# A change to a kernel

A Trainium2 kernel in raw Bass. Each change is traced through the code before it is run; then its result is given, and at the end why.

## The inputs

From the reference program:

~~~python
D_MODEL = 2048
BATCH = 1
SEQ = 256
DEPTH = 1
POOL_WIDTH = D_MODEL // 2
POOL_WINDOWS = (2, 4, 8, 16)
POOL_GROUP = POOL_WIDTH // len(POOL_WINDOWS)
LRU_WIDTH = D_MODEL // 2
LRU_HEADS = 8
LRU_HEAD_DIM = LRU_WIDTH // LRU_HEADS
CONV_WIDTH = 4
LRU_C = 8.0
MIX_WIDTH = POOL_WIDTH + LRU_WIDTH
IN_PROJ_WIDTH = POOL_WIDTH + 2 * LRU_WIDTH
PEER_HEADS = 8
PEER_N_KEYS = 128
PEER_N_EXPERTS = PEER_N_KEYS * PEER_N_KEYS
PEER_D_KEY = 256
PEER_HALF = PEER_D_KEY // 2
PEER_TOPK = 16
PEER_CHUNK = 128
EPS = 1e-6
CHUNK = 64
Q_BLOCK = 128
SB_HEADS = 8
SB_HEAD_DIM = 128
D_SB = SB_HEADS * SB_HEAD_DIM
D_CONV = D_MODEL // 2
CONV_WIDTH_2 = 31
D_FF = 4 * D_MODEL
IN_SPLITS = (D_SB, D_SB, D_SB, D_CONV, D_CONV, D_MODEL, D_MODEL)
D_IN = sum(IN_SPLITS)
_drawn_inputs = setup_inputs
def setup_inputs(seed=0):
    out = dict(first_inputs(seed))
    for name, value in second_inputs(seed + 1).items():
        if name != "x":
            out[name + "_2"] = value
    return out
def setup_inputs(seed=0):
    import zlib
    import numpy as np
    out = dict(_drawn_inputs(seed))
    spreads = {}
    factors = {'pool_b': 3.428,
     'gate_a_b': 22.026,
     'gate_x_b': 21.4,
     'g_pre_mix_2': 3.081,
     'g_conv_ln_2': 46.533,
     'b_conv_ln_2': 44.447,
     'g_post_mix_2': 10.321,
     'g_pre_mlp_2': 32.573,
     'g_post_mlp_2': 62.31,
     'b_in_2': 4.02,
     'b_dw_2': 5.443}
    for name, (base, spread) in spreads.items():
        noise = np.random.default_rng([zlib.crc32(name.encode()), seed]).standard_normal(out[name].shape)
        drawn = base * np.exp(spread * noise) if base else spread * noise
        out[name] = __import__('jax').numpy.asarray(drawn.astype(out[name].dtype))
    for name, factor in factors.items():
        out[name] = (out[name] * factor).astype(out[name].dtype)
    return out
~~~

## The kernel

This version passes the check below. Parts that the changes do not touch are left out, as marked.

~~~python
from contextlib import ExitStack
import concourse.bass as bass
from concourse import mybir
from concourse.alu_op_type import AluOpType as ALU
F32 = mybir.dt.float32
F32R = mybir.dt.float32r
U32 = mybir.dt.uint32
ACT = mybir.ActivationFunctionType
AX = mybir.AxisListType
T = 256
NRAW = 3
NW = 5
# ... lines 13 to 17 left out
COL0 = {}
NCOL = 0
for _n, _c in COLS:
    COL0[_n] = NCOL
    NCOL += _c
CI, CTRI, CONE, CIOTA, CRC, CEND = 0, 128, 256, 384, 512, 576
class Engine:
    def __init__(self, sem):
        self.sem, self.n, self.ops, self.waited = sem, 0, [], {}
    def wait(self, *tokens):
        for sem, value in tokens:
            if self.waited.get(sem.name, 0) < value:
                self.waited[sem.name] = value
                self.ops.append(lambda e, sem=sem, value=value: e.wait_ge(sem, value))
    def __call__(self, fn, *tokens):
# ... lines 33 to 35 left out
        self.ops.append(lambda e: fn(e).then_inc(sem, 1))
        return (self.sem, self.n)
    def dma(self, fn, sem, count, *tokens):
        self.wait(*tokens)
        self.ops.append(lambda e: fn(e).then_inc(sem, 16))
        return (sem, 16 * count)
# ... lines 42 to 44 left out
class Ring:
    def __init__(self, bufs):
        self.bufs, self.free, self.at = bufs, [[] for _ in bufs], -1
    def next(self):
        self.at = (self.at + 1) % len(self.bufs)
        return self.at
def build(nc, ins, out):
    ctx = ExitStack()
    with ctx:
        def sb(name, shape, dt=F32):
            return ctx.enter_context(nc.sbuf_tensor(name, shape, dt))
# ... lines 56 to 69 left out
        X = sb("X", [128, 16, T])
        zb = region(32768, "zb_mem",
                    [("ZB", [128, 16, 512], F32R)],
                    [("zb_pad0", [128, 16, T], F32), ("S1", [128, 8, T], F32), ("W1", [128, 8, T], F32)],
                    [("stage0", [128, 8, 16, 16], F32), ("stage1", [128, 8, 16, 16], F32),
                     ("oneA0", [128, 8, 128], F32), ("oneA1", [128, 8, 128], F32),
                     ("IJG", [128, 3, T], F32), ("TS", [128, 2, 128], F32), ("TP", [128, 2, 128], U32),
                     ("sel", [128, 3, 2, 128], F32)],
                    [("qkv", [128, 4, 3, T], F32), ("VT", [128, 4, T], F32), ("zs0", [128, 2, 384], F32),
                     ("zs1", [128, 2, 384], F32), ("sp0", [128, 2, 384], F32), ("sp1", [128, 2, 384], F32),
                     ("mask", [128, 384], F32), ("neg", [128, 384], F32)])
        ry = region(16384, "y_mem",
                    [("Y", [128, 16, T], F32)],
                    [("poolw", [128, 4, 2, 256], F32), ("gaw", [128, 8, 128], F32), ("gxw", [128, 8, 128], F32)],
                    [("y_pad1", [128, 8, T], F32), ("upa", [128, 2, 272], F32), ("upb", [128, 2, 272], F32)],
                    [("y_pad0", [128, 8, T], F32), ("keys", [128, 16, 128], F32)],
                    [("O", [128, 8, T], F32), ("CV", [128, 8, T], F32)])
        rr = region(39 * 1024, "rr_mem",
                    [("XC", [128, 8, T], F32), ("rg", [128, 8, T], F32), ("ig", [128, 8, T], F32),
                     ("gl", [128, 8, T], F32), ("XL0", [128, 260], F32), ("XL1", [128, 260], F32),
# ... lines 90 to 96 stand in the diff
                     ("cd0", [128, 16, 16], F32), ("cd1", [128, 16, 16], F32), ("tpa", [128, 2, 128], U32),
                     ("tpf", [128, 2, 128], F32), ("sm", [128, 4, 16], F32)],
                    [("rr_pad4", [128, 16, T], F32), ("oneB0", [128, 8, 128], F32), ("oneB1", [128, 8, 128], F32)],
                    [("U1", [128, 16, T], F32), ("U2", [128, 16, T], F32)],
                    [("SGS", [128, 16, T], F32), ("SGC", [128, 16, T], F32),
                     ("UC0", [128, 288], F32), ("UC1", [128, 288], F32), ("UC2", [128, 288], F32),
                     ("UC3", [128, 288], F32), ("UC4", [128, 288], F32)])
        con = sb("con", [128, CEND])
        col = sb("col", [128, NCOL])
# ... lines 106 to 112 stand in the diff
        tS = Ring([sb(f"tS{i}", [128, T]) for i in range(4)])
        tQ = Ring([sb(f"tQ{i}", [128, T]) for i in range(2)])
        GB = Ring([ctx.enter_context(nc.psum_tensor(f"G{i}", [128, 512], F32)) for i in range(4)])
        MB = Ring([ctx.enter_context(nc.psum_tensor(f"M{i}", [128, 512], F32)) for i in range(4)])
        scr = nc.dram_tensor("g_scratch", [8, 128, T * 16], F32, kind="Internal").ap()
        ident, tri, ones, iota = (con[:, c:c + 128] for c in (CI, CTRI, CONE, CIOTA))
        iota16 = con[:, CIOTA:CIOTA + 16]
        ZB, Y = zb["ZB"], ry["Y"]
        def C(name, i=0):
            return col[:, COL0[name] + i:COL0[name] + i + 1]
        PE, A, D, P = (Engine(sem(n)) for n in ("s_pe", "s_act", "s_dve", "s_pool"))
        SP = Engine(sem("s_sp"))
        s_raw = [sem(f"s_raw{i}") for i in range(NRAW)]
        s_in = {n: sem(f"s_{n}") for n in ("con", "col", "mask", "poolw", "gaw", "gxw", "keys")}
        s_x = [sem(f"s_x{i}") for i in range(4)]
        s_st = [sem("s_st0"), sem("s_st1")]
        s_gc, s_out = sem("s_gc"), sem("s_out")
        def tt(o, a, b, op):
            return lambda e: e.tensor_tensor(o, a, b, op)
# ... lines 132 to 135 left out
        def stt(o, a, s, b, op0, op1):
            return lambda e: e.scalar_tensor_tensor(out=o, in0=a, scalar=s, in1=b, op0=op0, op1=op1)
        def act(o, i, f, **k):
            return lambda e: e.activation(o, i, f, **k)
        def mm(o, l, r, start, stop):
            return lambda e: e.matmul(o, l, r, start=start, stop=stop, skip_group_check=True)
# ... lines 142 to 147 left out
        ld = {}
        xcut = (0, 2, 6, 11, 16)
        ldx = []
# ... lines 151 to 160 left out
        units = []
# ... lines 162 to 165 left out
        def unit2(w, m, Z, evac, order=((0, range(8)), (1, range(8))), kbase=0):
            hs = []
            for n, (kh, kks) in enumerate(order):
                hs.append((w[m, kbase + kh], Z, kh, list(kks), 0, n == 0, n == 1))
            unit(hs, evac)
        ready_a, ready_b = [[] for _ in range(16)], [[] for _ in range(16)]
        mm_half = {}
        w_tok = {}
        def prep(h):
# ... lines 175 to 177 left out
            src = halves[h][0]
            ld_tok = SP.dma(lambda e: e.dma_start(raw[r][:, :], src), s_raw[r], h // NRAW + 1,
                            *(w_tok[h - NRAW] if h >= NRAW else []))
            free = [mm_half[h - NW]] if h >= NW else []
            rw = raw[r][:, :].rearrange("p (k n) -> p k n", k=8)
            a = A(act(hi[w][:, :, :], rw, ACT.Copy), ld_tok, *free)
            c = pool_share(h // 2)
            toks = [a]
            if c < 8:
                toks.append(D(tt(lo[w][:, 0:8 - c, :], rw[:, 0:8 - c, :], hi[w][:, 0:8 - c, :].bitcast(F32), ALU.subtract), a))
            if c:
# ... lines 189 to 195 stand in the diff
            for h in range(a, b):
                _, Z, kh, kks, bk, start, stop = halves[h]
                if bk not in banks:
                    banks[bk] = GB.next()
                g = banks[bk]
                G = GB.bufs[g]
                PE.wait(*w_tok[h])
                if start:
                    PE.wait(*GB.free[g])
                ready = ready_a if Z is ZA else ready_b
                w = h % NW
                for n, kk in enumerate(kks):
                    k = 8 * kh + kk
                    PE.wait(*ready[k])
                    f = many(mm(G[:, 0:512], hi[w][:, kk, :], Z[:, k, :], start and n == 0, False),
                             mm(G[:, 0:256], lo[w][:, kk, :], Z[:, k, 0:256], False, stop and n == 7))
                    if n < 7:
# ... lines 213 to 218 stand in the diff
            i = tA.next()
            k = {} if scale is None else {"scale": scale}
            return i, A(act(tA.bufs[i][:, :], G[:, 256:512], ACT.Copy, **k), tok, *tA.free[i])
        def join(bank, i, a, dst, *tokens):
            G, g, tok = bank
            d = D(tt(dst, G[:, 0:256], tA.bufs[i][:, :], ALU.add), a, *tokens)
# ... lines 225 to 227 left out
        def join_s(bank, i, a):
            j = tS.next()
            return j, join(bank, i, a, tS.bufs[j][:, :], *tS.free[j])
        def split(Z, ready, k, src, scale, *tokens):
            if scale is None:
                a = A(act(Z[:, k, 0:256], src, ACT.Copy), *tokens)
                d = D(tt(Z[:, k, 256:512], src, Z[:, k, 0:256].bitcast(F32), ALU.subtract), a)
            else:
                a = A(act(Z[:, k, 0:256], src, ACT.Copy, scale=scale), *tokens)
                d = D(stt(Z[:, k, 256:512], src, scale, Z[:, k, 0:256].bitcast(F32), ALU.mult, ALU.subtract), a)
            ready[k] = [a, d]
            return d
        acc_free = [[], []]
        acc_tok = [None, None]
        def add_square(n, first, src, *tokens):
            if first:
                acc_tok[n] = A(act(acc[n][:, :], src, ACT.Square), *tokens, *acc_free[n])
                return acc_tok[n]
            q = tQ.next()
            t = A(act(tQ.bufs[q][:, :], src, ACT.Square), *tokens, *tQ.free[q])
            acc_tok[n] = P(tt(acc[n][:, :], acc[n][:, :], tQ.bufs[q][:, :], ALU.add), t, acc_tok[n])
            tQ.free[q] = [acc_tok[n]]
            return t
        def mean_of(src, *tokens):
            m = MB.next()
            t = PE(mm(MB.bufs[m][:, 0:256], ones, src, True, True), *tokens, *MB.free[m], ld["con"])
            return m, t
        def rstd(n, dst, count, *tokens):
            m, t = mean_of(acc[n][:, :], acc_tok[n])
            acc_free[n] = [t]
# ... lines 258 to 264 stand in the diff
        rtok = {}
        XC, rg, ig, gl, S1, W1 = (rr[n] if n in rr else zb[n] for n in ("XC", "rg", "ig", "gl", "S1", "W1"))
        XL = Ring([rr["XL0"], rr["XL1"]])
        UPr = Ring(UP)
        pad_tok = [P(lambda e, b=b: e.memset(b[:, 0:3], 0.0)) for b in (rr["XL0"], rr["XL1"])]
        upad = [P(lambda e, b=b: e.memset(b[:, :, 0:16], 0.0)) for b in UP]
        def start_x():
            for i in range(4):
                for k in range(xcut[i], xcut[i + 1]):
                    split(ZA, ready_a, k, X[:, k, :], C("g1", k), ldx[i], ld["col"])
# ... lines 275 to 281 left out
        def first_norm():
            rtok["R1"] = rstd(0, R1[:, :], 2048)
        at(post, 1, first_norm)
        hold[0] = 2
        sg_tok, xc_tok, gl_tok = {}, {}, {}
        def evac_lru_x(j):
            def ev(u, banks):
# ... lines 289 to 299 left out
                def gates():
                    m = MB.next()
                    M = MB.bufs[m]
# ... lines 303 to 311 left out
        def evac_gate(j):
            def ev(u, banks):
# ... lines 314 to 323 left out
        def evac_pool(g, mi):
            def ev(u, banks):
# ... lines 326 to 340 left out
        def pool_tail(g, x, b, toks, u):
            nonlocal up_busy
            src, t, w, n, bufs = b, toks, 1, 0, [upa, upb]
            while w < (2, 4, 8, 16)[g]:
                dst = bufs[n % 2]
                t = [D(tt(dst[:, :, 2 * w:272], src[:, :, 2 * w:272], src[:, :, w:272 - w], ALU.add), *t, *([sg_tok[7]] if up_busy == [sg_tok] else up_busy))]
                up_busy = []
                src, w, n = dst, 2 * w, n + 1
            dst = bufs[n % 2]
            rcg = con[:, CRC + 16 * g:CRC + 16 * g + 16].unsqueeze(1).broadcast_to([128, 2, 16])
            t1 = D(tt(dst[:, :, 16:32], src[:, :, 16:32], rcg, ALU.mult), *t, ld["con"])
# ... lines 352 to 355 left out
            def dense():
                nonlocal up_busy
                m = MB.next()
                M = MB.bufs[m]
# ... lines 360 to 366 left out
                for mi in range(2):
                    k = 2 * g + mi
                    s = tS.next()
                    S = tS.bufs[s]
# ... lines 371 to 405 left out
        def evac_wout(m):
            def ev(u, banks):
                i, a = low(banks[0])
                s, d = join_s(banks[0], i, a)
                b = tS.bufs[s]
                p = P(tt(X[:, m, :], b[:, :], X[:, m, :], ALU.add), d)
                tS.free[s] = [p]
                x_tok[m] = p
                add_square(0, m == 0, X[:, m, :], p)
                yield
                yield
                split(ZA, ready_a, m, X[:, m, :], C("g2", m), p, mm_half[2 * 24 - 1])
            return ev
        order = ((0, (6, 7, 4, 5, 2, 3, 0, 1)), (1, range(8)))
        for m in range(16):
            unit2(ins["w_out"], m, ZB, evac_wout(m), order)
        def norm2():
            rtok["R2"] = rstd(0, R2[:, :], 2048)
        at(post, 41, norm2)
        hold[40] = 42
        ld_keys = {}
# ... lines 427 to 433 stand in the diff
        QT = Ring([tS.bufs[0]])
        q_tok, q_buf, key_bank, key_tok = {}, {}, {}, {}
        NEG = -3.0e38
        zb_old = []
        def top16(jobs, width):
            rs = [mr.next() for _ in jobs]
            R = [mr.bufs[r][:, 0:width] for r in rs]
            d = [D(lambda e, v=v, src=src: e.max(v[:, 0:8], src), *toks) for src, v, i, toks in jobs]
            f = [D(lambda e, n=n, v=v, src=src: e.match_replace(R[n], v[:, 0:8], src, NEG), d[n], *mr.free[rs[n]])
                 for n, (src, v, i, toks) in enumerate(jobs)]
            for n, (src, v, i, toks) in enumerate(jobs):
                D(lambda e, i=i, v=v, src=src: e.max_index(i[:, 0:8], v[:, 0:8], src), d[n])
            g = [D(lambda e, n=n, v=v: e.max(v[:, 8:16], R[n]), f[n]) for n, (src, v, i, toks) in enumerate(jobs)]
            for n, (src, v, i, toks) in enumerate(jobs):
# ... lines 448 to 450 left out
        def evac_wq(h, half):
            def ev(u, banks):
# ... lines 453 to 458 left out
                def scores():
                    m = key_bank[h, half] = MB.next()
                    M = MB.bufs[m]
# ... lines 462 to 467 left out
                def route():
                    m = key_bank[h, half]
                    M = MB.bufs[m]
# ... lines 471 to 478 left out
        rk, ck = {}, {}
        def cand(h):
            jobs = []
            for t in range(2):
                c = cd.next()
                b = cd.bufs[c]
                v1 = Vk[:, t, h, 0, :].unsqueeze(2).broadcast_to([128, 16, 16])
                v2 = Vk[:, t, h, 1, :].unsqueeze(1).broadcast_to([128, 16, 16])
                p = P(tt(b[:, :, :], v1, v2, ALU.add), rk[h, 0], rk[h, 1], *cd.free[c])
                jobs.append((b[:, :, :].rearrange("p a b -> p (a b)"), TS[:, t, 16 * h:16 * h + 16],
                             TP[:, t, 16 * h:16 * h + 16], [p]))
            ck[h] = top16(jobs, 256)
            cd.free[0] = cd.free[1] = [ck[h]]
        for h in range(8):
            for half in range(2):
                unit2(ins["wq"], 2 * h + half, ZA, evac_wq(h, half))
        U0 = len(units)
        dec = {}
        def decode_a(t):
            a = P(lambda e: e.tensor_copy(If[:, t, :, :, :], Ik[:, t, :, :, :]), rk[7, 1])
            d = D(ts(rr["tpa"][:, t, :], TP[:, t, :], 4, ALU.logical_shift_right), ck[7])
            dec["pa", t] = D(lambda e: e.tensor_copy(sel[:, 0, t, :], rr["tpa"][:, t, :]), d)
            d = D(ts(rr["tpa"][:, t, :], TP[:, t, :], 15, ALU.bitwise_and), dec["pa", t])
# ... lines 502 to 605 stand in the diff
        def evac_u(jc, j):
            def ev(u, banks):
                i, a = low(banks[0])
                s, d = join_s(banks[0], i, a)
                b = tS.bufs[s]
                p = P(tt(b[:, :], b[:, :], R2[:, :], ALU.mult), d)
# ... lines 612 to 618 stand in the diff
                    a = A(act(b[:, :], b[:, :], ACT.Gelu_apprx_tanh), p)
# ... lines 620 to 640 stand in the diff
                b = tA.bufs[i]
                p = P(tt(b[:, :], b[:, :], X[:, m, :], ALU.add), a)
                d = join(banks[0], i, p, X[:, m, :])
                x_tok[m] = d
                yield
                if jc == 7:
                    add_square(0, m == 0, X[:, m, :], d)
                    p = A(act(X[:, m, :], X[:, m, :], ACT.Copy, scale=C("gf", m)), d)
                    add_square(1, m == 0, X[:, m, :], p)
                    x_tok[m] = p
                    yield
                    split(ZA, ready_a, m, X[:, m, :], C("gpm", m), p, last_zA[0])
            return ev
        last_zA = [None]
        def chunk_u(jc):
            s = len(units)
            for j in range(16):
                unit2(ins["pu"], 16 * jc + j, ZA, evac_u(jc, j))
            if jc == 7:
                at(pre, len(units), lambda: last_zA.__setitem__(0, mm_half[units[s + 15][1] - 1]))
            return s
        def chunk_v(jc):
# ... lines 663 to 677 stand in the diff
            split_a(0)
# ... lines 679 to 686 stand in the diff
            chunk_u(jc)
            chunk_v(jc)
        F0 = len(units)
        def norm_f():
            t = rstd(0, R3[:, :], 2048)
            rtok["RF"] = t
            m, t2 = mean_of(acc[1][:, :], acc_tok[1])
            acc_free[1] = [t2]
            j = tS.next()
            b = tS.bufs[j]
            p = P(tt(b[:, :], R3[:, :], R3[:, :], ALU.mult), t, *tS.free[j])
            d = D(tt(b[:, :], MB.bufs[m][:, 0:256], b[:, :], ALU.mult), p, t2)
            MB.free[m] = [d]
            a = A(act(b[:, :], b[:, :], ACT.Sqrt, scale=1.0 / 2048, bias=C("eps")), d)
# ... lines 701 to 712 stand in the diff
        zb_dead = {}
        def open_f():
            last = mm_half[units[F0 - 1][1] - 1]
            zb_dead[0] = last
            zb_dead["mask"] = A.dma(lambda e: e.dma_start(zb["mask"][:, :], ins["con"][:, CEND:CEND + 384]),
                                    s_in["mask"], 1, last)
            zb_dead["mask"] = A.dma(lambda e: e.dma_start(zb["neg"][:, :], ins["con"][:, CEND + 384:CEND + 768]),
                                    s_in["mask"], 2, last)
            for i in range(5):
                ucpad.append(P(lambda e, i=i: e.memset(rr[f"UC{i}"][:, 0:30], 0.0), gc["free"][0]))
        ucpad = []
        at(pre, F0, open_f)
# ... lines 725 to 727 left out
        def evac_glu_b(j):
            def ev(u, banks):
# ... lines 730 to 740 left out
        def evac_glu_a(j):
            def ev(u, banks):
# ... lines 743 to 771 left out
        def evac_qkv(h, w):
            def ev(u, banks):
# ... lines 774 to 789 left out
        def attention(h0):
# ... lines 791 to 800 left out
            for h in (h0, h0 + 1):
                m = MB.next()
                M = MB.bufs[m]
# ... lines 804 to 818 left out
            for h in (h0, h0 + 1):
                n = h - h0
                m = MB.next()
                M = MB.bufs[m]
# ... lines 823 to 832 left out
            M = MB.bufs[m]
# ... lines 834 to 847 left out
        def evac_sig(dst, n, bcol):
            def ev(u, banks):
# ... lines 850 to 855 left out
                a = A(act(dst[:, n, :], b[:, :], ACT.Sigmoid, bias=C("b_in", bcol)), p)
                tS.free[s] = [a]
                sg2[dst.name, n] = a
            return ev
# ... lines 860 to 865 left out
        FG = len(units)
        for n in range(16):
            unit2(ins["w_in2"], 40 + n, ZA, evac_sig(rr["SGS"], n, 40 + n))
            unit2(ins["w_in2"], 56 + n, ZA, evac_sig(rr["SGC"], n, 56 + n))
        for s in range(F0 + 2, FG + 14):
            at(post, s, lambda: conv_step(5))
# ... lines 872 to 880 stand in the diff
        def ln_sub():
            for j in range(8):
                p = P(tt(CV[:, j, :], CV[:, j, :], Rn[0][:, :], ALU.subtract), ln["mu"])
                add_square(0, j == 0, CV[:, j, :], p)
            ln["c"] = p
        def ln_rstd():
            ln["r"] = rstd(0, Rn[0][:, :], 1024, ln["c"])
        def ln_mul():
            ln["x"] = D(tt(CV[:, :, :], CV[:, :, :], Rn[0][:, :].unsqueeze(1).broadcast_to([128, 8, T]), ALU.mult), ln["r"])
        def ln_silu(j0):
            for j in range(j0, j0 + 4):
                a = A(act(CV[:, j, :], CV[:, j, :], ACT.Silu, scale=C("gcl", j), bias=C("bcl", j)), ln["x"])
                split(ZB, ready_b, 8 + j, CV[:, j, :], None, a, av_last[0])
        def o_split(j0):
# ... lines 895 to 906 stand in the diff
        merged = []
        def evac_merge(m):
            def ev(u, banks):
                s1, s2 = rr["SGS"], rr["SGC"]
                i, a = low(banks[0])
                s, d = join_s(banks[0], i, a)
                b = tS.bufs[s]
# ... lines 914 to 916 left out
                c = tS.bufs[r]
                yield
                p2 = P(tt(c[:, :], c[:, :], s2[:, m, :], ALU.mult), d, sg2["SGC", m])
                p = P(tt(b[:, :], b[:, :], c[:, :], ALU.add), p, p2)
                tS.free[r] = [p]
                merged[:] = [p]
                yield
                tS.free[s] = [split(ZA, ready_a, m, b[:, :], None, p, mm_half[units[H0 - 1][1] - 1])]
            return ev
        for m in range(16):
            unit([(ins["w_sc"][m, 0], ZB, 0, list(range(8)), 0, True, True),
                  (ins["w_sc"][m, 1], ZB, 1, list(range(8)), 1, True, True)], evac_merge(m))
        W0 = len(units)
        y_tok = {}
        def evac_wo(m):
            def ev(u, banks):
                i, a = low(banks[0])
                d = join(banks[0], i, a, Y[:, m, :], *ready_b[0], *ready_b[7], *ready_b[15])
                y_tok[m] = d
                add_square(0, m == 0, Y[:, m, :], d)
# ... lines 937 to 942 stand in the diff
                       ALU.mult), ld["col"])
        for m in range(16):
            unit2(ins["w_o"], m, ZA, evac_wo(m))
        M0 = len(units)
        def post_mix():
            r = rstd(0, R1[:, :], 2048, ln["x"])
            last = mm_half[units[M0 - 1][1] - 1]
            U1, U2 = rr["U1"], rr["U2"]
            hi_tok = {}
            def lows(n):
                k = slice(2 * n, 2 * n + 2)
                d = D(tt(ZA[:, k, 256:512], U2[:, k, :], ZA[:, k, 0:256].bitcast(F32), ALU.subtract), hi_tok[n])
                ready_a[2 * n] = ready_a[2 * n + 1] = [hi_tok[n], d]
            for n in range(8):
                k = slice(2 * n, 2 * n + 2)
                d = D(tt(U2[:, k, :], U2[:, k, :], R1[:, :].unsqueeze(1).broadcast_to([128, 2, T]), ALU.mult), r,
                      *u_tok[2 * n], *u_tok[2 * n + 1])
                t = (P if n % 2 else D)(tt(U2[:, k, :], U2[:, k, :], U1[:, k, :], ALU.add), d)
                hi_tok[n] = A(act(ZA[:, k, 0:256], U2[:, k, :], ACT.Copy), t, last)
                if n:
                    lows(n - 1)
# ... lines 964 to 975 stand in the diff
                    x_tok[m], y_tok[m] = p, t
            acc_tok[0] = D(lambda e: e.tensor_reduce(acc[0][:, :], Y[:, :, :].rearrange("p k t -> p t k"), AX.X, ALU.add),
                           t, *acc_free[0])
            for m in range(16):
                y_tok[m] = acc_tok[0]
# ... lines 981 to 988 stand in the diff
                s, d = join_s(banks[0], i, a)
                b = tS.bufs[s]
                p = P(tt(b[:, :], b[:, :], R3[:, :], ALU.mult), d, rtok["R3"])
                yield
                d = D(stt(b[:, :], b[:, :], 0.0, b[:, :], ALU.max, ALU.mult), p)
                yield
                before = [d_last[c - 1]] if c else [mm_half[units[W0 - 1][1] - 1]]
                tS.free[s] = [split(ZB, ready_b, j, b[:, :], None, d, *before)]
            return ev
        d_last = {}
        def evac_down(c, m):
            def ev(u, banks):
                i, a = low(banks[0])
                b = tA.bufs[i]
                if c:
                    a = P(tt(b[:, :], b[:, :], Y[:, m, :], ALU.add), a, y_tok[m])
                d = join(banks[0], i, a, Y[:, m, :], y_tok[m])
                y_tok[m] = d
# ... lines 1007 to 1010 left out
            return ev
        for c in range(4):
            for j in range(16):
                unit2(ins["w_up"], 16 * c + j, ZA, evac_up(c, j))
            s = len(units)
            for m in range(16):
                unit2(ins["w_down"], m, ZB, evac_down(c, m), kbase=2 * c)
            at(pre, len(units), lambda c=c, s=s: d_last.__setitem__(c, mm_half[units[s + 15][1] - 1]))
        def finish():
            r = rstd(0, R1[:, :], 2048)
            for n in range(8):
                k = slice(2 * n, 2 * n + 2)
                d = D(tt(Y[:, k, :], Y[:, k, :], R1[:, :].unsqueeze(1).broadcast_to([128, 2, T]), ALU.mult), r,
                      y_tok[2 * n], y_tok[2 * n + 1])
                t = (P if n % 3 == 1 else D)(tt(X[:, k, :], X[:, k, :], Y[:, k, :], ALU.add), d, x_tok[2 * n + 1])
                o = SP.dma(lambda e, k=k: e.dma_start(out[:, k, :], X[:, k, :]), s_out, n + 1, t)
            SP.wait(o)
        def prelude():
            start_x()
# ... lines 1030 to 1036 stand in the diff
            t = A(act(sp4[:, 0, :], lam, ACT.Abs), ld["col"])
            t = A(act(sp4[:, 0, :], sp4[:, 0, :], ACT.Exp, scale=-1.0), t)
            t = A(act(sp4[:, 0, :], sp4[:, 0, :], ACT.Ln, bias=1.0), t)
            t2 = D(ts(sp4[:, 1, :], lam, -1.0, ALU.mult, 0.0, ALU.max), ld["col"])
            t = D(tt(sp4[:, 1, :], sp4[:, 1, :], sp4[:, 0, :], ALU.add), t, t2)
            t = D(ts(sp4[:, 2, :], sp4[:, 1, :], 4.0, ALU.mult), t)
            ini['sp'] = D(ts(sp4[:, 1, :], sp4[:, 1, :], -8.0, ALU.mult), t)
        prelude()
        N = len(units)
        nxt = 3
        waiting = []
        for u in range(N + 1):
            if u:
                waiting.append((u - 1, banks))
            evs = []
            while waiting and hold.get(waiting[0][0], 0) <= u:
                w, b = waiting.pop(0)
                evs.append(units[w][2](u, b))
            for ev in evs[:-1]:
                for _ in ev:
                    pass
            ev = evs[-1] if evs else iter(())
# ... lines 1059 to 1100 left out
    before = (i[:, None] < i[None, :]).astype(f)
# ... lines 1102 to 1149 left out
~~~

## The check

Each version is built for the chip and then run in the instruction-level simulator with its race detector on. The run must end, and the outputs must be finite and agree with the reference within bounds. A version can fail by a data race, a semaphore race, a deadlock, NaN or inf, wrong values, a read of memory that it has not written, or a refusal by the build. The simulator fills memory that was never written with NaN and refuses most reads of bytes that still belong to an earlier tile. The race detector takes semaphore waits and drains, with what follows from them, as order. Queue order serves between TensorE's matmuls and transposes, except in the row-tile case below; on another engine it does not order a compute instruction's write after an earlier compute instruction's read, whatever the distance. It also counts as data races, when nothing orders them, two engines on one PSUM bank and 32-partition quadrant, reads included; two matmuls from different row tiles of one tiling mode into one bank and quadrant; and two Pool instructions in which different Q7 cores both read or both write the same 16 partitions, the cores being counted from each operand's start partition. A wait on an engine's compute instruction covers its earlier compute instructions. Most reads of SBUF or PSUM bytes last written under another tensor's name are refused, padding included.

## Change 1, to the kernel above

~~~diff
--- before.py
+++ after.py
@@ -90,7 +90,7 @@
                      ("UP0", [128, 2, 272], F32), ("UP1", [128, 2, 272], F32)],
                     [("rr_pad0", [128, 8, T], F32), ("sqx", [128, 16, T], F32)],
                     [("A1", [128, 16, T], F32), ("Gc", [128, T, 16], F32)],
-                    [("rr_pad1", [128, 16, T], F32), ("eq", [128, 8, 16, 16], F32), ("Vk", [128, 2, 8, 2, 16], F32),
+                    [("eq1", [128, 8, 16, 16], F32), ("rr_pad5", [128, 8, T], F32), ("eq0", [128, 8, 16, 16], F32), ("Vk", [128, 2, 8, 2, 16], F32),
                      ("Ik", [128, 2, 8, 2, 16], U32), ("If", [128, 2, 8, 2, 16], F32),
                      ("mr0", [128, 256], F32), ("mr1", [128, 256], F32)],
                     [("rr_pad2", [128, 16, T], F32), ("rr_pad3", [128, 16, T], F32),
@@ -106,7 +106,7 @@
         UP = [rr["UP0"], rr["UP1"]]
         upa, upb = ry["upa"], ry["upb"]
         sp4 = sb("sp4", [128, 3, 8])
-        gfm, gpp = sb("gfm", [128, 16]), sb("gpp", [128, 16])
+        gpp, warm = sb("gpp", [128, 16]), sb("warm", [128, 1])
         Rn = [sb(f"R{i}", [128, T]) for i in range(3)]
         acc = [sb(f"acc{i}", [128, T]) for i in range(2)]
         tA = Ring([sb(f"tA{i}", [128, T]) for i in range(3)])
@@ -189,7 +189,7 @@
                 toks.append(P(tt(lo[w][:, 8 - c:8, :], rw[:, 8 - c:8, :], hi[w][:, 8 - c:8, :].bitcast(F32), ALU.subtract), a))
             w_tok[h] = toks
         def pool_share(u):
-            return 4 if 42 <= u < U0 + 28 else 2
+            return 5 if 42 <= u < U0 + 4 else 4 if U0 + 4 <= u < U0 + 28 else 2
         def products(u):
             a, b, _ = units[u]
             banks = {}
@@ -213,6 +213,9 @@
                         PE.ops.append(f)
                     else:
                         mm_half[h] = PE(f)
+                if h == a:
+                    for fn in mid.get(u, []):
+                        fn()
             return [(GB.bufs[banks[k]], banks[k], mm_half[b - 1]) for k in sorted(banks)]
         def low(bank, scale=None):
             G, g, tok = bank
@@ -258,7 +261,7 @@
             a = A(act(dst, MB.bufs[m][:, 0:256], ACT.Sqrt, scale=1.0 / count, bias=C("eps")), t, *tokens)
             MB.free[m] = [a]
             return D(lambda e: e.reciprocal(dst, dst), a)
-        pre, post, hold = {}, {}, {}
+        pre, mid, post, hold = {}, {}, {}, {}
         def at(where, step, fn):
             where.setdefault(step, []).append(fn)
         R1, R2, R3 = Rn
@@ -427,7 +430,7 @@
         def load_keys():
             ld_keys[0] = A.dma(lambda e: e.dma_start(ry["keys"][:, :, :], ins["keys"]), s_in["keys"], 1, up_busy[0], sg_tok[7])
         at(post, 30, load_keys)
-        Vk, Ik, If, eq = rr["Vk"], rr["Ik"], rr["If"], rr["eq"]
+        Vk, Ik, If, eqs = rr["Vk"], rr["Ik"], rr["If"], Ring([rr["eq0"], rr["eq1"]])
         TS, TP, sel, sm, IJG = zb["TS"], zb["TP"], zb["sel"], rr["sm"], zb["IJG"]
         mr = Ring([rr["mr0"], rr["mr1"]])
         cd = Ring([rr["cd0"], rr["cd1"]])
@@ -502,104 +505,121 @@
             dec["pb", t] = D(lambda e: e.tensor_copy(sel[:, 1, t, :], rr["tpa"][:, t, :]), d)
             dec["if", t] = a
         def decode_b(t, half):
-            digit = sel[:, half, t, :].rearrange("p (h k) -> p h k", h=8)
+            q = eqs.next()
+            eq = eqs.bufs[q]
+            e3 = eq[:, :, :, :].rearrange("p h k a -> p (h k) a")
             io = iota16.unsqueeze(1).broadcast_to([128, 128, 16])
-            e3 = eq[:, :, :, :].rearrange("p h k a -> p (h k) a")
-            p = D(tt(e3, sel[:, half, t, :].unsqueeze(2).broadcast_to([128, 128, 16]), io, ALU.is_equal),
-                  dec["pb", t], *dec.get("eq", []))
-            for h in range(8):
-                p2 = P(tt(eq[:, h, :, :], eq[:, h, :, :],
-                          If[:, t, h, half, :].unsqueeze(1).broadcast_to([128, 16, 16]), ALU.mult), p, dec["if", t])
-            d = D(lambda e: e.tensor_reduce(rr["tpf"][:, half, :], e3, AX.X, ALU.add), p2)
-            dec["eq"] = [d]
-            dec["sel", t, half] = d
+            d = D(tt(e3, sel[:, half, t, :].unsqueeze(2).broadcast_to([128, 128, 16]), io, ALU.is_equal),
+                  dec["pb", t], *eqs.free[q])
+            def pick():
+                rows = If[:, t, :, half, :].unsqueeze(2).broadcast_to([128, 8, 16, 16])
+                dec["pick", t, half] = P(tt(eq[:, :, :, :], eq[:, :, :, :], rows, ALU.mult), d, dec["if", t])
+            def total():
+                dst = rr["tpf"][:, half, :]
+                dec["sel", t, half] = D(lambda e: e.tensor_reduce(dst, e3, AX.X, ALU.add), dec["pick", t, half],
+                                        *([dec["turned", 0, half]] if t else []))
+                eqs.free[q] = [dec["sel", t, half]]
             def turn():
                 m = MB.next()
                 M = MB.bufs[m]
-                t1 = PE(lambda e: e.transpose(M[:, 0:128], rr["tpf"][:, half, :], ident), d, *MB.free[m])
+                t1 = PE(lambda e: e.transpose(M[:, 0:128], rr["tpf"][:, half, :], ident), dec["sel", t, half], *MB.free[m])
                 a = A(act(IJG[:, half, 128 * t:128 * t + 128], M[:, 0:128], ACT.Copy), t1)
                 MB.free[m] = [a]
-                dec["eq"] = [d, t1]
+                dec["turned", t, half] = t1
                 dec["ijg", t, half] = a
-            return turn
+            return pick, total, turn
         def softmax(t):
             s3 = TS[:, t, :].rearrange("p (h k) -> p h k", h=8)
             g = sel[:, 2, t, :]
             g3 = g.rearrange("p (h k) -> p h k", h=8)
             d = D(tt(g3, s3, s3[:, :, 0:1].broadcast_to([128, 8, 16]), ALU.subtract), ck[7])
-            a = A(act(g, g, ACT.Exp), d)
-            d = D(lambda e: e.tensor_reduce(sm[:, t, 0:8], g3, AX.X, ALU.add), a)
-            d = D(lambda e: e.reciprocal(sm[:, t, 0:8], sm[:, t, 0:8]), d)
-            d = D(tt(g3, g3, sm[:, t, 0:8].unsqueeze(2).broadcast_to([128, 8, 16]), ALU.mult), d)
-            dec["g", t] = d
+            dec["e", t] = A(act(g, g, ACT.Exp), d)
+            def norm():
+                d = D(lambda e: e.tensor_reduce(sm[:, t, 0:8], g3, AX.X, ALU.add), dec["e", t])
+                d = D(lambda e: e.reciprocal(sm[:, t, 0:8], sm[:, t, 0:8]), d)
+                dec["g", t] = D(tt(g3, g3, sm[:, t, 0:8].unsqueeze(2).broadcast_to([128, 8, 16]), ALU.mult), d)
             def turn():
                 m = MB.next()
                 M = MB.bufs[m]
-                t1 = PE(lambda e: e.transpose(M[:, 0:128], g, ident), d, *MB.free[m])
+                t1 = PE(lambda e: e.transpose(M[:, 0:128], g, ident), dec["g", t], *MB.free[m])
                 a = A(act(IJG[:, 2, 128 * t:128 * t + 128], M[:, 0:128], ACT.Copy), t1)
                 MB.free[m] = [a]
                 dec["ijg", t, 2] = a
-            return turn
-        def sched_decode(t, u):
-            at(post, u, lambda: decode_a(t))
-            def b(half):
-                turn = decode_b(t, half)
-                at(post, u + 2 + half, turn)
-            at(post, u + 1, lambda: b(0))
-            at(post, u + 2, lambda: b(1))
-            def s():
-                turn = softmax(t)
-                at(post, u + 2, turn)
-            at(post, u + 1, s)
-        sched_decode(0, U0 + 4)
-        sched_decode(1, U0 + 6)
+            return norm, turn
+        def steps_b(t, half, u):
+            pick, total, turn = decode_b(t, half)
+            at(post, u + 1, pick)
+            at(post, u + 2, total)
+            at(post, u + 3, turn)
+        def steps_s(t, u):
+            norm, turn = softmax(t)
+            at(post, u + 1, norm)
+            at(post, u + 2, turn)
+        D0 = U0 + 4
+        at(post, D0, lambda: (decode_a(0), decode_a(1)))
+        for n, (t, half) in enumerate(((0, 0), (0, 1), (1, 0), (1, 1))):
+            at(post, D0 + 1 + n, lambda t=t, half=half, n=n: steps_b(t, half, D0 + 1 + n))
+        at(post, D0 + 1, lambda: steps_s(0, D0 + 1))
+        at(post, D0 + 2, lambda: steps_s(1, D0 + 2))
         stage = Ring([zb["stage0"], zb["stage1"]])
         oA, oB = Ring([zb["oneA0"], zb["oneA1"]]), Ring([rr["oneB0"], rr["oneB1"]])
         st_w = []
         st_count = [0, 0]
-        def spread(c0):
-            s = stage.next()
+        def one_hot(c):
+            need = [dec["ijg", c // 128, k] for k in range(3)]
+            a, b = oA.next(), oB.next()
+            OA, OB = oA.bufs[a], oB.bufs[b]
+            io = iota.unsqueeze(1).broadcast_to([128, 8, 128])
+            db = D(tt(OB[:, :, :], io, IJG[:, 1, c:c + 8].unsqueeze(2).broadcast_to([128, 8, 128]), ALU.is_equal),
+                   *need, dec["sel", 1, 0], *oB.free[b])
+            da = D(tt(OA[:, :, :], io, IJG[:, 0, c:c + 8].unsqueeze(2).broadcast_to([128, 8, 128]), ALU.is_equal),
+                   *oA.free[a])
+            gated = []
+            for n in range(4):
+                gated.append(A(act(OB[:, n, :], OB[:, n, :], ACT.Copy, scale=IJG[:, 2, c + n:c + n + 1]), db))
+            p = P(tt(OB[:, 4:8, :], OB[:, 4:8, :], IJG[:, 2, c + 4:c + 8].unsqueeze(2).broadcast_to([128, 4, 128]),
+                     ALU.mult), db)
+            oh[c] = (a, b, da, gated + [p] * 4)
+        oh = {}
+        def spread(c):
+            if c % 16 == 0:
+                stage.next()
+            s = stage.at
             S = stage.bufs[s]
-            for q in range(2):
-                c = c0 + 8 * q
-                need = [dec["ijg", c // 128, k] for k in range(3)]
-                a, b = oA.next(), oB.next()
-                OA, OB = oA.bufs[a], oB.bufs[b]
-                io = iota.unsqueeze(1).broadcast_to([128, 8, 128])
-                da = D(tt(OA[:, :, :], io, IJG[:, 0, c:c + 8].unsqueeze(2).broadcast_to([128, 8, 128]), ALU.is_equal),
-                       *need, *oA.free[a])
-                db = D(tt(OB[:, :, :], io, IJG[:, 1, c:c + 8].unsqueeze(2).broadcast_to([128, 8, 128]), ALU.is_equal),
-                       *dec["eq"], *oB.free[b])
-                gated = []
+            a, b, da, gated = oh[c]
+            for v in range(2):
+                m = MB.next()
+                M = MB.bufs[m]
                 for n in range(4):
-                    gated.append(A(act(OB[:, n, :], OB[:, n, :], ACT.Copy, scale=IJG[:, 2, c + n:c + n + 1]), db))
-                p = P(tt(OB[:, 4:8, :], OB[:, 4:8, :], IJG[:, 2, c + 4:c + 8].unsqueeze(2).broadcast_to([128, 4, 128]),
-                         ALU.mult), db)
-                for v in range(2):
-                    m = MB.next()
-                    M = MB.bufs[m]
-                    for n in range(4):
-                        k = 4 * v + n
-                        t = PE(mm(M[:, 128 * n:128 * n + 128], OA[:, k, :], OB[:, k, :], True, True),
-                               da, gated[k] if k < 4 else p, *(MB.free[m] if n == 0 else []))
-                    src = M[:, :].rearrange("p (c k j) -> p k c j", c=4, k=8)
-                    w = 8 * q + 4 * v
-                    e = A(act(S[:, :, w:w + 4, :], src, ACT.Copy), t, *stage.free[s])
-                    MB.free[m] = [e]
-                oA.free[a], oB.free[b] = [t], [t]
-            st_count[s] += 1
-            dst = scr[:, :, 16 * c0:16 * c0 + 256].rearrange("k p n -> p k n")
-            w = A.dma(lambda e: e.dma_start(dst, S[:, :, :, :].rearrange("p k c j -> p k (c j)")), s_st[s], st_count[s], e)
-            stage.free[s] = [w]
-            st_w.append(w)
+                    k = 4 * v + n
+                    t = PE(mm(M[:, 128 * n:128 * n + 128], oA.bufs[a][:, k, :], oB.bufs[b][:, k, :], True, True),
+                           da, gated[k], *(MB.free[m] if n == 0 else []))
+                w = c % 16 + 4 * v
+                e = A(act(S[:, :, w:w + 4, :], M[:, :].rearrange("p (c k j) -> p k c j", c=4, k=8), ACT.Copy),
+                      t, *stage.free[s])
+                MB.free[m] = [e]
+            oA.free[a], oB.free[b] = [t], [t]
+            if c % 16 == 8:
+                st_count[s] += 1
+                dst = scr[:, :, 16 * (c - 8):16 * (c - 8) + 256].rearrange("k p n -> p k n")
+                w = A.dma(lambda e: e.dma_start(dst, S[:, :, :, :].rearrange("p k c j -> p k (c j)")), s_st[s],
+                          st_count[s], e)
+                stage.free[s] = [w]
+                st_w.append(w)
+        G0 = U0 + 11
         for n in range(16):
-            at(post, U0 + 10 + n, lambda n=n: spread(16 * n))
+            if n == 0:
+                at(post, G0 - 1, lambda: (one_hot(0), one_hot(8)))
+            at(mid, G0 + n, lambda n=n: spread(16 * n))
+            at(post, G0 + n, lambda n=n: spread(16 * n + 8))
+            if n < 15:
+                at(post, G0 + n, lambda n=n: (one_hot(16 * n + 16), one_hot(16 * n + 24)))
         Gc = rr["Gc"]
         gc = {"n": 0, "free": []}
         def load_g(jc):
             gc["n"] += 1
             gc[jc] = SP_G.dma(lambda e: e.dma_start(Gc[:, :, :].rearrange("p c j -> p (c j)"), scr[jc]), s_gc, gc["n"],
-                              *st_w[-2:], *gc["free"], *dec["eq"], *oB.free[0], *oB.free[1])
+                              *st_w[-2:], *gc["free"], *oB.free[0], *oB.free[1])
         SP_G = A
         A1 = rr["A1"]
         a_tok = {}
@@ -612,7 +632,7 @@
                 yield
                 if jc < 2:
                     dst = (Y if jc == 0 else A1)[:, j, :]
-                    old = list(key_tok.values()) if jc == 0 else [dec["g", 1], ck[7]]
+                    old = list(key_tok.values()) if jc == 0 else [*eqs.free[1]]
                     a_tok[jc, j] = A(act(dst, b[:, :], ACT.Gelu_apprx_tanh), p, *old)
                     tS.free[s] = [a_tok[jc, j]]
                 else:
@@ -620,21 +640,32 @@
                     p = P(tt(b[:, :], b[:, :], Gc[:, :, j], ALU.mult), a, gc[jc])
                     gc["free"] = [p]
                     yield
-                    tS.free[s] = [split(ZB, ready_b, j, b[:, :], None, p, v_last[jc - 1])]
-            return ev
-        def gate_a(jc, j):
+                    tS.free[s] = [split(ZB, ready_b, j, b[:, :], None, p, v_last[jc - 1][j // 8])]
+            return ev
+        def gate_a(jc, j0):
             B = Y if jc == 0 else A1
-            p = P(tt(B[:, j, :], B[:, j, :], Gc[:, :, j], ALU.mult), a_tok[jc, j], gc[jc])
-            a_tok[jc, j] = p
+            k = slice(j0, j0 + 4)
+            p = P(tt(B[:, k, :], B[:, k, :], Gc[:, :, k].rearrange("p c j -> p j c"), ALU.mult),
+                  *[a_tok[jc, j] for j in range(j0, j0 + 4)], gc[jc])
+            for j in range(j0, j0 + 4):
+                a_tok[jc, j] = p
             gc["free"] = [p]
         def split_a(jc):
             B = Y if jc == 0 else A1
-            for j in range(16):
-                split(ZB, ready_b, j, B[:, j, :], None, a_tok[jc, j],
-                      *([v_last[jc - 1]] if jc else [st_w[-1], st_w[-2], PE_last[0]]))
+            hi_tok = {}
+            def lows(n):
+                k = slice(2 * n, 2 * n + 2)
+                d = D(tt(ZB[:, k, 256:512], B[:, k, :], ZB[:, k, 0:256].bitcast(F32), ALU.subtract), hi_tok[n])
+                ready_b[2 * n] = ready_b[2 * n + 1] = [hi_tok[n], d]
+            for n in range(8):
+                k = slice(2 * n, 2 * n + 2)
+                hi_tok[n] = A(act(ZB[:, k, 0:256], B[:, k, :], ACT.Copy), a_tok[jc, 2 * n], a_tok[jc, 2 * n + 1],
+                              *([v_last[jc - 1][n // 4]] if jc else [st_w[-1], st_w[-2], PE_last[0]]))
+                if n:
+                    lows(n - 1)
+            lows(7)
         v_last = {}
         PE_last = [None]
-        gf_tok = D(tt(gfm[:, :], col[:, COL0["gf"]:COL0["gf"] + 16], col[:, COL0["gpm"]:COL0["gpm"] + 16], ALU.mult), ld["col"])
         def evac_v(jc, m):
             def ev(u, banks):
                 i, a = low(banks[0])
@@ -663,15 +694,15 @@
             s = len(units)
             for m in range(16):
                 unit2(ins["pv"], m, ZB, evac_v(jc, m), kbase=2 * jc)
-            at(pre, len(units), lambda: v_last.__setitem__(jc, mm_half[units[s + 15][1] - 1]))
+            at(pre, len(units), lambda: v_last.__setitem__(jc, [mm_half[units[s + 15][0]], mm_half[units[s + 15][0] + 1]]))
             if jc >= 1 and jc < 7:
                 at(post, s + 1, lambda: load_g(jc + 1))
             return s
         chunk_u(0)
         u1 = chunk_u(1)
-        at(post, U0 + 26, lambda: load_g(0))
-        for j in range(16):
-            at(post, U0 + 28 + j // 5, lambda j=j: gate_a(0, j))
+        at(post, U0 + 27, lambda: load_g(0))
+        for n in range(4):
+            at(post, U0 + 29 + n // 2, lambda n=n: gate_a(0, 4 * n))
         v0 = len(units)
         def before_v0():
             PE_last[0] = oA.free[oA.at][0]
@@ -679,8 +710,8 @@
         at(pre, v0, before_v0)
         chunk_v(0)
         at(post, v0, lambda: load_g(1))
-        for j in range(16):
-            at(post, v0 + 4 + j // 2, lambda j=j: gate_a(1, j))
+        for n in range(4):
+            at(post, v0 + 4 + 2 * n, lambda n=n: gate_a(1, 4 * n))
         at(pre, v0 + 16, lambda: split_a(1))
         chunk_v(1)
         for jc in range(2, 8):
@@ -701,12 +732,12 @@
             d = D(lambda e: e.reciprocal(b[:, :], b[:, :]), a)
             rtok["RC"] = P(tt(R2[:, :], b[:, :], R3[:, :], ALU.mult), d)
             tS.free[j] = [rtok["RC"]]
-        at(post, F0 + 1, norm_f)
-        hold[F0] = F0 + 2
+        at(post, F0 + 2, norm_f)
+        hold[F0] = F0 + 3
         def scale_x(m):
             x_tok[m] = P(tt(X[:, m, :], X[:, m, :], R3[:, :], ALU.mult), x_tok[m], *ready_a[m])
         for m in range(16):
-            at(post, F0 + 3 + m, lambda m=m: scale_x(m))
+            at(post, F0 + 4 + m, lambda m=m: scale_x(m))
         qkv, VT, O, CV = zb["qkv"], zb["VT"], ry["O"], ry["CV"]
         zsr, spr = Ring([zb["zs0"], zb["zs1"]]), Ring([zb["sp0"], zb["sp1"]])
         UC = Ring([rr[f"UC{i}"] for i in range(5)])
@@ -872,9 +903,10 @@
         at(post, FG + 14, lambda: conv_step(1000))
         ln = {}
         SQ8 = None
-        def ln_mean():
+        def ln_sum():
             ln["s"] = D(lambda e: e.tensor_reduce(Rn[0][:, :], CV[:, :, :].rearrange("p k t -> p t k"), AX.X, ALU.add),
                         *conv_tok.values())
+        def ln_mean():
             m, t = mean_of(Rn[0][:, :], ln["s"])
             ln["mu"] = D(ts(Rn[0][:, :], MB.bufs[m][:, 0:256], 1.0 / 1024, ALU.mult), t)
             MB.free[m] = [ln["mu"]]
@@ -895,12 +927,13 @@
             for j in range(j0, j0 + 4):
                 split(ZB, ready_b, j, O[:, j, :], None, o_tok[j], av_last[0], o_tok[7])
         at(pre, FG, lambda: acc_free[0].extend(sg.free[0]) or acc_free[1].extend(sg.free[1]))
-        at(post, FG + 15, ln_mean)
-        at(post, FG + 16, ln_sub)
-        at(post, FG + 18, ln_rstd)
-        at(post, FG + 19, ln_mul)
-        at(post, FG + 21, lambda: ln_silu(0))
-        at(post, FG + 22, lambda: ln_silu(4))
+        at(post, FG + 15, ln_sum)
+        at(post, FG + 16, ln_mean)
+        at(post, FG + 17, ln_sub)
+        at(post, FG + 21, ln_rstd)
+        at(post, FG + 22, ln_mul)
+        at(post, FG + 24, lambda: ln_silu(0))
+        at(post, FG + 25, lambda: ln_silu(4))
         at(post, FG + 10, lambda: o_split(0))
         at(post, FG + 11, lambda: o_split(4))
         H0 = len(units)
@@ -937,6 +970,7 @@
                 yield
                 u_tok[m] = [A(act(rr["U1"][:, m, :], X[:, m, :], ACT.Copy, scale=C("gpmlp", m)), x_tok[m], *merged),
                             A(act(rr["U2"][:, m, :], Y[:, m, :], ACT.Copy, scale=gpp[:, m:m + 1]), d, gpp_tok)]
+                y_tok[m] = A(act(Y[:, m, :], Y[:, m, :], ACT.Copy, scale=C("gpost", m)), d)
             return ev
         u_tok = {}
         gpp_tok = D(tt(gpp[:, :], col[:, COL0["gpost"]:COL0["gpost"] + 16], col[:, COL0["gpmlp"]:COL0["gpmlp"] + 16],
@@ -964,12 +998,14 @@
             lows(7)
             rtok["R1"] = r
         at(pre, M0, post_mix)
+        def warm_sqrt():
+            A(act(warm[:, :], gpp[:, 0:1], ACT.Sqrt, scale=0.0), gpp_tok)
+        at(post, M0 - 3, warm_sqrt)
         def norm_mlp_a():
             for n in range(4):
                 k = slice(4 * n, 4 * n + 4)
-                for m in range(4 * n, 4 * n + 4):
-                    d = D(stt(Y[:, m, :], Y[:, m, :], C("gpost", m), R1[:, :], ALU.mult, ALU.mult), rtok["R1"], y_tok[m],
-                          *u_tok[m])
+                d = D(tt(Y[:, k, :], Y[:, k, :], R1[:, :].unsqueeze(1).broadcast_to([128, 4, T]), ALU.mult), rtok["R1"],
+                      y_tok[4 * n + 3])
                 p = P(tt(X[:, k, :], X[:, k, :], Y[:, k, :], ALU.add), d, *u_tok[4 * n + 3], x_tok[4 * n + 3])
                 t = A(act(Y[:, k, :], X[:, k, :], ACT.Square), p)
                 for m in range(4 * n, 4 * n + 4):
@@ -981,8 +1017,8 @@
         def norm_mlp_b():
             rtok["R3"] = rstd(0, R3[:, :], 2048, x_tok[15])
         at(post, M0, norm_mlp_a)
-        at(post, M0 + 2, norm_mlp_b)
-        hold[M0] = M0 + 3
+        at(post, M0 + 3, norm_mlp_b)
+        hold[M0] = M0 + 4
         def evac_up(c, j):
             def ev(u, banks):
                 i, a = low(banks[0])
@@ -1030,7 +1066,7 @@
             sqx = rr["sqx"]
             for i in range(4):
                 k = slice(xcut[i], xcut[i + 1])
-                t = A(act(sqx[:, k, :], X[:, k, :], ACT.Square), ldx[i])
+                t = P(tt(sqx[:, k, :], X[:, k, :], X[:, k, :], ALU.mult), ldx[i])
             ini['sqx'] = acc_tok[0] = D(lambda e: e.tensor_reduce(acc[0][:, :], sqx[:, :, :].rearrange("p k t -> p t k"),
                                                                   AX.X, ALU.add), t)
             lam = col[:, COL0["lam"]:COL0["lam"] + 8]
~~~

### Trace

**Step 1. Inventory, in diff order.**
- `rr` region: `rr_pad1` (16 KiB) becomes `eq1` (8 KiB) plus `rr_pad5` (8 KiB). `eq` becomes `eq0`.
- `gfm` goes and `warm` [128,1] arrives.
- `pool_share` becomes 5, 4 or 2.
- `products` gains a `mid` hook after the first half of a unit.
- `eqs` is a two-slot Ring over `eq0` and `eq1`.
- Decode: `decode_b` splits into compare, `pick`, `total` and `turn`. `softmax` splits into exp, `norm` and `turn`. Start steps are D0 = U0+4 onward.
- `spread` splits into `one_hot` and `spread(c)`, with stage slots, MB banks and the `s_st` count.
- `load_g` drops `dec["eq"]`; the A1 write waits on `eqs.free[1]`.
- `gate_a` takes four columns; `split_a` works in pairs; `v_last` holds two tokens.
- `norm_f`, the layer-norm steps, `norm_mlp_b` and the holds move by one or more steps.
- `Y` is pre-scaled by `gpost` on A; `norm_mlp_a` uses one `tt`; `warm_sqrt` is added.
- `sqx` moves from A to P.

**Step 2. Layout.** `eq1` spans bytes 0 to 8191, the pad runs to 16383 and `eq0` starts at 16384, where `eq` stood. `Vk` (2 KiB) through `mr1` end at 32768 as before. `eq1` shares bytes with the first half of A1, and `eq0` with Gc and `oneB0`/`oneB1`. Total size is unchanged, so there is no space question.

**Step 3. `pool_share` = 5.** D takes `lo[w][:, 0:3]` and P takes `lo[w][:, 3:8]`. All eight planes are written once, and both tokens are in `w_tok`. This is sound.

**Step 4. `mid`.** Can a matmul group in MB disturb the open group in GB? The page on PSUM says `first_mm` clears bits only in the 2 KiB bank it writes, and each M and G tensor is [128,512] fp32, one full bank. The partial sum survives. Waits name only tokens already recorded, so the inserted calls follow the recorded order and cannot form a cycle.

**Step 5. The `eqs` ring: in what order do its users run?** The static registrations are
`at(post, D0 + 1 + n, lambda ...: steps_b(t, half, D0 + 1 + n))`, with n = 0..3 for (0,0), (0,1), (1,0), (1,1). They enter the lists while the schedule is being built. `steps_b` then registers `pick` at u+1, `total` at u+2 and `turn` at u+3, at the time it runs. `where.setdefault(step, []).append(fn)` puts those behind whatever is already in the list.

- Post D0+1: n=0 runs `decode_b(0,0)`. `eqs.next()` gives q = 0. D writes `eq0`. `pick` goes to D0+2, `total` to D0+3, `turn` to D0+4.
- Post D0+2: n=1 runs `decode_b(0,1)` with q = 1, D writes `eq1`, and its `total` goes to D0+4. Later in this list `pick(0,0)` runs: P reads and writes `eq0`.
- Post D0+3: the list is [steps_b for n=2 (static), `total(0,0)` (added at D0+1), `pick(0,1)` (added at D0+2)]. The first entry runs first. It gives q = 0 again.

**Step 6. What does the reuse of slot 0 wait for?** The write is
`d = D(tt(e3, sel..., io, ALU.is_equal), dec["pb", t], *eqs.free[q])`.
The free list is filled only by `eqs.free[q] = [dec["sel", t, half]]` inside `total`. `total(0,0)` stands behind this entry in the same list, so `eqs.free[0]` is still the initial `[]`. The unpacked tuple holds nothing, and the only token is `dec["pb",1]`, a D token from D0.

**Step 7. Does something else order D after `pick(0,0)` on P?** `pick(0,0)` is recorded late in step D0+2. D would need a token from P recorded at or after it, directly or through another engine.
- `total(0,0)` waits on `dec["pick",0,0]`, but is issued on D after the overwrite.
- `norm(0)` waits on `dec["e",0]`, an A token recorded at D0+1, before `pick(0,0)`.
- `join_s` waits on `tS.free`, left four units earlier, whose P multiply predates `pick`.
- A weight `prep` waits for `mm_half[h - NW]`, five halves back, whose P share was prepared before step D0+2's posts.

None of these four waits covers `pick`. None of them orders the write of `eq0` for (1,0) after the Pool read and write of `eq0` for (0,0). The loop body that walks `post` is left out, so list order rests on `at` appending.

**Step 8. Consequence.** On D the queue holds compare(1,0) into `eq0`, then `total(0,0)` reading `eq0`. Even on a kind schedule `total(0,0)` sums the wrong one-hot content, so `tpf[:,0,:]` is wrong too. Slot 1 repeats the pattern at D0+4: compare(1,1) goes ahead of `total(0,1)`. The values would be wrong as well, but the unordered access comes first.

**Step 9. Rest of decode.** `tpf` reuse: `total(1,0)` at D0+5 needs `dec["turned",0,0]`, set at D0+4; `total(1,1)` at D0+6 needs the one from D0+5. Both exist. The `pick` operand `If[:, t, :, half, :]` broadcast to [128,8,16,16] has three free dimensions, matching the three-dimensional patterns the Trainium skill names for `tensor_tensor`. The last `turn` is at D0+7 = U0+11; of the turns `one_hot(0)` at U0+10 needs only those of t=0, and the first c of 128 is asked for at G0+7.

**Step 10. `one_hot` and `spread`.** `one_hot(0)` takes slots 0 and `one_hot(8)` slots 1; `spread(0)` and `spread(8)` release them before the next pair. Stage advances at c%16==0, and one DMA goes out at c%16==8. `oneB0` over `eq0` waits on `dec["sel",1,0]`, the last `eq0` reader.

**Step 11. Remaining moves.** A1 writes wait on `dec["sel",1,1]` through `eqs.free[1]`, filled by U0+16. `v_last` as two halves matches k 0..7 and 8..15 of ZB. The `Y` prescale by A is in place after U2's read on the same engine; `norm_mlp_a` waits on `y_tok[4n+3]`, a later A token that covers U2's. `acc` squares read `Y[:, m, :]` on A before the rescale too.

**Step 12. Weighing.** The overwrite of `eq0` at D0+3 follows from registration order and an empty free list. It is met during decode, before any output exists, and wrong expert indices would be only its later effect. The forecast is a data race between the Vector compare and the Pool multiply on `eq0`.

Verdict before the run: it fails with a data race (chance of passing: 8 in 100).

### Result

The version failed with a data race.

~~~text
RaceCondition: Single-core race (core 0)
READ(eq0) without proper synchronization with prior op WRITE(eq0) which is DVE instruction #580, but this READ is only synchronized with DVE instructions through #577.
Prior Instruction I-10904 : DVE TensorTensor out=[dt.float32@eq0_set:[[2048, 128], [1, 2048]]] in=[dt.float32@sel_set+128:[[768, 128], [1, 128], [0, 16]], dt.float32@con_set+384:[[576, 128], [0, 128], [1, 16]]] op=AluOpType.is_equal  update:S[s_dve]++1
Current Instruction I-10906 : DVE TensorReduce wait:S[s_pool]>=249 out=[dt.float32@tpf_set:[[256, 128], [1, 128]]] in=[dt.float32@eq0_set:[[2048, 128], [16, 128], [1, 16]]] op=AluOpType.add axis=AxisListType.X  update:S[s_dve]++1
~~~

## Trying a fix

Steps 5, 6 and 8 found this: DVE #580 (I-10904) is the `is_equal` for (1,0), and I-10906 is `total(0,0)`, behind it on `eq0`. Repair must run each `total` before its slot's next compare, yet keep `total(1,0)` ahead of `one_hot(0)`.

~~~diff
--- before.py
+++ after.py
@@ -551,4 +551,6 @@
             at(post, u + 1, pick)
             at(post, u + 2, total)
+            if t == 0:
+                at(post, u + 2, lambda: steps_b(1, half, u + 2))
             at(post, u + 3, turn)
         def steps_s(t, u):
@@ -558,5 +560,5 @@
         D0 = U0 + 4
         at(post, D0, lambda: (decode_a(0), decode_a(1)))
-        for n, (t, half) in enumerate(((0, 0), (0, 1), (1, 0), (1, 1))):
+        for n, (t, half) in enumerate(((0, 0), (0, 1))):
             at(post, D0 + 1 + n, lambda t=t, half=half, n=n: steps_b(t, half, D0 + 1 + n))
         at(post, D0 + 1, lambda: steps_s(0, D0 + 1))
~~~

Each t=1 compare now follows the matching t=0 `total` in one list, so `eqs.free[q]` holds that DVE token, which also covers `pick`. Steps stay D0+3 and D0+4; `dec["sel",1,0]` exists at D0+5, before `one_hot(0)` at D0+6, and both `turned` tokens precede their use. Both slots are mended. The remaining risk is a later fault the race hid, such as the in-place `Y` rescale, though `evac_v` already uses that pattern and passes. Chance of passing: 80 in 100.

The patched version passed the check.

The run confirms the cause and the patch together, though the patched version was not run on a chip. The patch cures the fault: each t=1 compare now finds its slot's release recorded, and both compares keep steps D0+3 and D0+4. It gives up no part of the change. Registering the t=0 totals ahead of those compares in the lists would also do. The slot 1 half was not tested alone. The loop that walks the `post` lists is left out; that it runs each list from front to back is inferred, and the message and the passing run agree with it.

## Why change 1 failed

A ring's free list guards a slot only once the slot's release is recorded, and here no other wait stood in for it; that rule is in the code. The passing kernel recorded compare, multiplies and reduction within one `decode_b` call and gave the compare `*dec.get("eq", [])`. A chip would be harmed: queue order alone puts another compare's values in the slot before the sum, and the Trainium skill's VectorE page says the DRAIN does not make a same-engine read-after-write safe.

The trace in hindsight. Steps 5 and 6 decided it.

Step 5, "the list is [steps_b for n=2 (static), `total(0,0)`..., `pick(0,1)`...]", is incomplete. The printed code also puts softmax `turn(0)` between the last two and `norm(1)` after them. The first two places stand.

Step 12, "between the Vector compare and the Pool multiply on `eq0`", names another pair than the message, which sets the compare against the Vector TensorReduce. Step 8 had that order but counted it only as wrong values, not as an unsynchronised read.

The Pool pair of step 7 is ordered by another chain: `evac_u`'s Pool multiply at D0+3, A's Gelu that waits for it, and D's share of the next weight `prep`, which waits for A's copy behind that Gelu. In the patched version the list order behind both slots is mended, and the changes closed in steps 2 to 4 and 9 to 11 are kept.

To carry over. When a one-call sequence is split into deferred steps over a ring of buffers, write out each step's callback list in registration order and check that the slot's release is recorded before the callback that reuses it, or that another wait there covers the slot's last user. Check the old contents' reader on the same engine too, since it may be queued behind the new write.
